# A change to a kernel

A Trainium2 kernel in Tile for eight cores. Each change is traced through the code before it is run; then its result is given, and at the end why.

## The inputs

From the reference program:

~~~python
D_MODEL = 2048
BATCH = 1
SEQ = 256
DEPTH = 1
PLE_DIM = 256
D_FF = ((8 * D_MODEL // 3 + 255) // 256) * 256
MIX_WIDTH = D_MODEL
GDN_HEAD_DIM = 128
GDN_WIDTH = MIX_WIDTH // 2
GDN_HEADS = GDN_WIDTH // GDN_HEAD_DIM
SSM_HEAD_DIM = 64
SSM_WIDTH = MIX_WIDTH - GDN_WIDTH
SSM_HEADS = SSM_WIDTH // SSM_HEAD_DIM
SSM_GROUPS = 2
SSM_STATE = 128
CONV_K = 4
CHUNK = 64
EPS = 1e-6
GDN_QKV_DIM = 3 * GDN_WIDTH
SSM_XBC_DIM = SSM_WIDTH + 2 * SSM_GROUPS * SSM_STATE
IN_SIZES = (GDN_QKV_DIM, GDN_WIDTH, GDN_HEADS, GDN_HEADS, SSM_WIDTH, SSM_XBC_DIM, SSM_HEADS)
IN_DIM = sum(IN_SIZES)
IN_SPLITS = tuple(int(s) for s in np.cumsum(IN_SIZES)[:-1])
kernel_name = 'hybrid_gdn_ssd_macaron_block'
~~~

The reference program's inputs, by name, type and shape, before any split over the cores:

~~~text
x: bfloat16 [1, 256, 2048]
p: bfloat16 [1, 1, 256, 256]
ffn1_norm: bfloat16 [1, 2048]
ffn1_w_gate: bfloat16 [1, 2048, 5632]
ffn1_w_up: bfloat16 [1, 2048, 5632]
ffn1_w_down: bfloat16 [1, 5632, 2048]
mix_norm: bfloat16 [1, 2048]
w_in: bfloat16 [1, 2048, 6688]
gdn_conv_w: bfloat16 [1, 4, 3072]
gdn_a_log: bfloat16 [1, 8]
gdn_dt_bias: bfloat16 [1, 8]
gdn_out_norm: bfloat16 [1, 128]
ssm_conv_w: bfloat16 [1, 4, 1536]
ssm_conv_b: bfloat16 [1, 1536]
ssm_a_log: bfloat16 [1, 16]
ssm_dt_bias: bfloat16 [1, 16]
ssm_d: bfloat16 [1, 16]
ssm_out_norm: bfloat16 [1, 1024]
w_out: bfloat16 [1, 2048, 2048]
ffn2_norm: bfloat16 [1, 2048]
ffn2_w_gate: bfloat16 [1, 2048, 5632]
ffn2_w_up: bfloat16 [1, 2048, 5632]
ffn2_w_down: bfloat16 [1, 5632, 2048]
ple_norm: bfloat16 [1, 2048]
ple_w_gate: bfloat16 [1, 2048, 2048]
ple_w_proj: bfloat16 [1, 256, 2048]
ple_post_norm: bfloat16 [1, 2048]
final_norm: bfloat16 [2048]
~~~

## The kernel

This version passes the check below.

~~~python
import concourse.bass as bass
from concourse import mybir
C = ("core_a", "core_b", "hbm")
BF = mybir.dt.bfloat16
F32 = mybir.dt.float32
I32 = mybir.dt.int32
ALU = mybir.AluOpType
ACT = mybir.ActivationFunctionType
G = [list(range(8))]
EPS = 1e-6
def input_shard_spec():
    return {
        "ffn1_w_gate": (None, None, C),
        "ffn1_w_up": (None, None, C),
        "ffn1_w_down": (None, C, None),
        "ffn2_w_gate": (None, None, C),
        "ffn2_w_up": (None, None, C),
        "ffn2_w_down": (None, C, None),
        "ple_w_gate": (None, None, C),
        "ple_w_proj": (None, None, C),
        "gdn_a_log": (None, C),
        "gdn_dt_bias": (None, C),
        "ssm_a_log": (None, C),
        "ssm_dt_bias": (None, C),
        "ssm_d": (None, C),
        "ssm_out_norm": (None, C),
    }
def kernel(tc, ins, outs):
    nc = tc.nc
    pools = []
    def pool(name, bufs=1, psum=False):
        p = (tc.psum_pool if psum else tc.sbuf_pool)(name=name, bufs=bufs)
        pools.append(p)
        return p.__enter__()
    cst = pool("cst")
    wp = pool("wp")
    act = pool("act")
    wk = pool("wk", bufs=2)
    w1 = pool("w1", bufs=1)
    acc = pool("acc", bufs=3, psum=True)
    sma = pool("sma", bufs=3, psum=True)
    smb = pool("smb", bufs=2, psum=True)
    half = [0]
    tf = pool("tf", bufs=3)
    bg = pool("bg", bufs=4)
    def accp(shape=(128, 512), dt=F32):
        return acc.tile(list(shape), dt, name="accp")
    def smp(shape=(128, 512), dt=F32):
        return (sma, smb)[half[0]].tile(list(shape), dt, name=f"smp{half[0]}")
    mm = nc.tensor.matmul
    nc.scalar.preload_act_table_set("natural_log_exp_and_others")
    V = nc.vector
    S = nc.scalar
    P = nc.gpsimd
    bias = cst.tile([128, 4], F32, name="bias")
    for i, v in enumerate((1.0, EPS, 128.0 * EPS * EPS)):
        V.memset(bias[:, i:i + 1], v)
    one, eps, eps2 = (bias[:, i:i + 1] for i in range(3))
    def rsq(out, in_, alpha, beta=eps):
        S.activation(out, in_, ACT.Ln, scale=alpha, bias=beta)
        S.activation(out, out, ACT.Exp, scale=-0.5)
    def sigmoid(out, in_, final=None, scale=None):
        n = out.shape[0]
        if scale is None:
            V.tensor_scalar(out=out, in0=in_, scalar1=-43.0, scalar2=None, op0=ALU.max)
        else:
            V.tensor_scalar(out=out, in0=in_, scalar1=scale, scalar2=-43.0, op0=ALU.mult, op1=ALU.max)
        S.activation(out, out, ACT.Exp, scale=-1.0)
        S.activation(out, out, ACT.Ln, bias=one[0:n])
        S.activation(out if final is None else final, out, ACT.Exp, scale=-1.0)
    wca = cst.tile([128, 6, 256], BF, name="wca")
    def load_wca(i, n):
        src = ins[n][:] if n == "final_norm" else ins[n][0]
        return nc.sync.dma_start(out=wca[:, i, :], in_=src.rearrange("(c f) -> c f", f=256).unsqueeze(1).to_broadcast([8, 16, 256]))
    wq, wdmas, consts = [], [], []
    def wload(out, in_):
        wq.append((out, in_))
    depth = [3]
    gate = [None, 0]
    def issue(n, after=None):
        if after:
            gate[:] = [after, depth[0]]
        for _ in range(min(n, len(wq))):
            out, in_ = wq.pop(0)
            d = nc.sync.dma_start(out=out, in_=in_)
            deps = [w.ins.name for w in wdmas[-depth[0]:][:1]] if len(wdmas) >= depth[0] else []
            if gate[1]:
                gate[1] -= 1
                deps.append(gate[0])
            for dep in deps:
                tc.add_manual_dep(d.ins, dep, mybir.DependencyInfo(mybir.DependencyClass.Sync, mybir.DependencyReason.DATA), reason="pace")
            wdmas.append(d)
            if len(wdmas) > 2:
                for _ in range(2):
                    if consts:
                        d = consts.pop(0)()
                        if gate[1]:
                            tc.add_manual_dep(d.ins, gate[0], mybir.DependencyInfo(mybir.DependencyClass.Sync, mybir.DependencyReason.DATA), reason="pace")
    def load_gu(l):
        tiles = []
        g, u = ins[f"ffn{l}_w_gate"][0], ins[f"ffn{l}_w_up"][0]
        t0 = wp.tile([128, 16, 512], BF, name="gu0")
        t1 = wp.tile([128, 16, 896], BF, name="gu1")
        def load(t, c, src, o, n, kk):
            for k in range(0, 16, kk):
                wload(t[:, k:k + kk, c:c + n], src[k * 128:(k + kk) * 128, o:o + n].rearrange("(k p) f -> p k f", p=128))
        load(t0, 0, g, 0, 256, 8)
        load(t0, 256, u, 0, 256, 8)
        load(t1, 0, g, 256, 448, 4)
        load(t1, 512, u, 256, 384, 4)
        load(t1, 448, u, 640, 64, 8)
        return [t0, t1]
    def load_down(l):
        t = wp.tile([128, 6, 2048], BF, name="wd")
        d = ins[f"ffn{l}_w_down"][0]
        for k in range(5):
            wload(t[:, k, :], d[k * 128:(k + 1) * 128, :])
        wload(t[0:64, 5, :], d[640:704, :])
        return t
    gu1 = load_gu(1)
    wd1 = load_down(1)
    pid_s = nc.sync.partition_id()
    xo = act.tile([128, 2, 256], BF, name="xo")
    for h in range(2):
        nc.sync.dma_start(out=xo[:, h, :],
                          in_=ins["x"][0, bass.ds(pid_s * 16 + h * 128, 16), :].rearrange("a (c f) -> c a f", f=256))
    load_wca(0, "ffn1_norm")
    issue(2)
    rows2 = cst.tile([32, 128], BF, name="rows2")
    cb = cst.tile([1, 3, 128], BF, name="cb")
    sc = cst.tile([128, 8], BF, name="sc")
    p_in = act.tile([128, 2, 256], BF, name="p_in", tag="t_p")
    wpj = wk.tile([128, 2, 256], BF, name="wpj", tag="sg")
    gs = pid_s // 4
    hsl, gsl = bass.ds(pid_s * 128, 128), bass.ds(gs * 128, 128)
    scw = ins["ssm_conv_w"][0]
    D = nc.sync.dma_start
    consts += [
        lambda: D(out=p_in[:], in_=ins["p"][0, 0].rearrange("(h p) f -> p h f", p=128)),
        lambda: D(out=wpj[:], in_=ins["ple_w_proj"][0].rearrange("(k p) f -> p k f", p=128)),
    ]
    for c0, n, w in ((0, "gdn_a_log", 1), (1, "ssm_a_log", 2), (3, "gdn_dt_bias", 1), (4, "ssm_dt_bias", 2), (6, "ssm_d", 2)):
        consts.append(lambda c0=c0, n=n, w=w: D(out=sc[:, c0:c0 + w], in_=ins[n][0:1, :].to_broadcast([128, w])))
    consts += [
        lambda: load_wca(4, "ple_post_norm"),
        lambda: load_wca(1, "mix_norm"),
        lambda: D(out=rows2[12:16, :], in_=scw[:, hsl]),
        lambda: D(out=rows2[24:25, :], in_=ins["ssm_out_norm"][:, :]),
        lambda: D(out=rows2[25:26, :], in_=ins["gdn_out_norm"][:, :]),
    ]
    for s_ in range(3):
        consts.append(lambda s_=s_: D(out=rows2[s_ * 4:s_ * 4 + 4, :], in_=ins["gdn_conv_w"][0][:, s_ * 1024:(s_ + 1) * 1024][:, hsl]))
    for s_ in range(2):
        consts.append(lambda s_=s_: D(out=rows2[16 + s_ * 4:20 + s_ * 4, :], in_=scw[:, 1024 + s_ * 256:1280 + s_ * 256][:, gsl]))
    consts += [
        lambda: D(out=cb[0:1, 0, :], in_=ins["ssm_conv_b"][:, hsl]),
        lambda: D(out=cb[0:1, 1, :], in_=ins["ssm_conv_b"][:, 1024:1280][:, gsl]),
        lambda: D(out=cb[0:1, 2, :], in_=ins["ssm_conv_b"][:, 1280:1536][:, gsl]),
        lambda: load_wca(2, "ffn2_norm"),
        lambda: load_wca(3, "ple_norm"),
        lambda: load_wca(5, "final_norm"),
    ]
    win = wp.tile([128, 16, 1056], BF, name="win", tag="win")
    W = ins["w_in"][0]
    wcols = [(0, pid_s * 128), (1, pid_s * 128 + 1024), (2, pid_s * 128 + 2048), (3, pid_s * 128 + 5136),
             (4, gs * 128 + 6160), (5, gs * 128 + 6416), (7, pid_s * 128 + 4112), (6, pid_s * 128 + 3072)]
    wload(win[:, :, 1024:1040], W[:, 4096:4112].rearrange("(k p) f -> p k f", p=128))
    wload(win[:, :, 1040:1056], W[:, 6672:6688].rearrange("(k p) f -> p k f", p=128))
    for i, o in wcols:
        for k in (0, 8):
            wload(win[:, k:k + 8, i * 128:(i + 1) * 128],
                  W[k * 128:(k + 8) * 128, bass.ds(o, 128)].rearrange("(k p) f -> p k f", p=128))
    wo = wp.tile([128, 2, 2048], BF, name="wo")
    for i in range(2):
        wload(wo[:, i, :], ins["w_out"][0][bass.ds(pid_s * 128 + i * 1024, 128), :])
    gu2 = load_gu(2)
    wd2 = load_down(2)
    wpl = wp.tile([128, 16, 256], BF, name="wpl", tag="win")
    for k in (0, 8):
        wload(wpl[:, k:k + 8, :], ins["ple_w_gate"][0][k * 128:(k + 8) * 128, :].rearrange("(k p) f -> p k f", p=128))
    identf = cst.tile([128, 128], F32, name="identf")
    V.memset(identf[:], 1.0)
    P.affine_select(out=identf[:], in_=identf[:], pattern=[[-1, 128]], compare_op=ALU.is_equal, fill=0.0, base=0, channel_multiplier=1)
    e16 = cst.tile([128, 16], F32, name="e16")
    V.tensor_reduce(out=e16[:], in_=identf[:].rearrange("p (r a) -> p a r", a=16), axis=mybir.AxisListType.X, op=ALU.add)
    e16f = cst.tile([128, 8, 16], F32, name="e16f")
    V.tensor_copy(e16f[:], e16[:].unsqueeze(1).to_broadcast([128, 8, 16]))
    ident = cst.tile([128, 128], BF, name="ident")
    V.tensor_copy(ident[:], identf[:])
    sel = cst.tile([128, 8, 8, 16], BF, name="sel")
    def late_constants1():
        V.memset(rows2[:], 0.0)
        V.memset(sel[:], 0.0)
        V.memset(ones[:], 1.0)
        V.memset(onesf[:], 1.0)
        V.memset(msk[:], 1.0)
        V.memset(cin[:, :, 0:3], 0.0)
        V.memset(bia4[:], 0.0)
        for c in range(8):
            V.tensor_copy(sel[:, c, c, :], e16[:])
        V.memset(um[:], 1.0)
        P.affine_select(out=um[:], in_=um[:], pattern=[[1, 128]], compare_op=ALU.is_ge, fill=0.0, base=0, channel_multiplier=-1)
        V.tensor_scalar(out=mneg[:, 0, :], in0=um[:], scalar1=-1.0, scalar2=1e30, op0=ALU.add, op1=ALU.mult)
        V.tensor_scalar(out=mneg[:, 1, :], in0=um[:], scalar1=1e30, scalar2=None, op0=ALU.mult)
        for i, n in ((0, 16), (1, 32), (2, 64)):
            nb = 128 // n
            P.affine_select(out=msk[:, i, :], in_=msk[:, i, :], pattern=[[-n, nb], [0, n]], compare_op=ALU.is_ge, fill=0.0, base=0, channel_multiplier=1)
            P.affine_select(out=msk[:, i, :], in_=msk[:, i, :], pattern=[[n, nb], [0, n]], compare_op=ALU.is_ge, fill=0.0, base=n - 1, channel_multiplier=-1)
        for i in (3, 2, 1):
            V.tensor_sub(msk[:, i, :], msk[:, i, :], msk[:, i - 1, :])
    def late_constants2():
        for j, o in ((0, pid_v), (1, pid_v * 2 + 16), (2, pid_v * 2 + 17)):
            V.tensor_copy(selm[:, j:j + 1], identf[0:32, bass.ds(o, 1)])
        V.tensor_scalar(out=selm[:, 3:4], in0=identf[0:32, bass.ds(pid_v + 8, 1)], scalar1=-1.0, scalar2=None, op0=ALU.mult)
        ps = smp((128, 32), BF)
        nc.tensor.transpose(ps[:], rows2[:], ident[0:32, 0:32])
        V.tensor_copy(pc[:], ps[:])
        for i in range(24):
            P.tensor_scalar(out=dg[:, i, :], in0=ident[:], scalar1=pc[:, i:i + 1], scalar2=0.0, op0=ALU.mult, op1=ALU.add)
        V.tensor_copy(scf[:], sc[:])
        V.tensor_copy(bia4[:, 0:3], sc[:, 3:6])
        S.activation(nega[:], scf[:, 0:3], ACT.Exp)
        V.tensor_scalar(out=nega[:], in0=nega[:], scalar1=-1.0, scalar2=None, op0=ALU.mult)
        for r in range(2):
            V.tensor_copy(dsk[r * 64:(r + 1) * 64, :], scf[r * 64:(r + 1) * 64, 6 + r:7 + r])
    ones = cst.tile([128, 128], BF, name="ones")
    onesf = cst.tile([1, 128], F32, name="onesf")
    um = cst.tile([128, 128], F32, name="um")
    mneg = cst.tile([128, 2, 128], F32, name="mneg")
    msk = cst.tile([128, 4, 128], BF, name="msk")
    selm = cst.tile([32, 4], F32, name="selm")
    pc = cst.tile([128, 32], F32, name="pc")
    dg = cst.tile([128, 24, 128], BF, name="dg")
    scf = cst.tile([128, 8], F32, name="scf")
    bia4 = cst.tile([128, 4], F32, name="bia4")
    nega = cst.tile([128, 3], F32, name="nega")
    dsk = cst.tile([128, 1], F32, name="dsk")
    cin = cst.tile([128, 6, 259], BF, name="cin")
    def bcast(out, in_, stream, **pat):
        with tc.collective(replica_groups=G, shared_outs=[out], sems=1, stream=stream) as cc:
            cc.remote_dma_broadcast_einops(out, in_, remote_sem=cc.sems[0], **pat)
            cc.wait_inc(cc.sems[0], 16, acquire=[out])
    def val(g):
        while True:
            try:
                next(g)
            except StopIteration as e:
                return e.value
    def sumsq(h_ap, n=1):
        ss = wk.tile([128, n], F32, name=f"ss{n}")
        for i in range(n):
            junk = wk.tile([128, 256], BF, name="junk")
            S.activation(junk[:], h_ap if n == 1 else h_ap[:, i, :], ACT.Square, accum_out=ss[:, i:i + 1])
        yield
        pt = smp((128, n))
        mm(pt[:], e16f[:].rearrange("p r a -> p (r a)"), ss[:], start=True, stop=True)
        rstd = wk.tile([128, n], F32, name=f"rstd{n}")
        rsq(rstd[:], pt[:], 1.0 / 2048)
        return rstd
    last = [None]
    def norm_ag(hc, ni, h, dst):
        rstd = val(sumsq(hc))
        y = wk.tile([128, 256], BF, name="y")
        V.scalar_tensor_tensor(out=y[:], in0=hc, scalar=rstd[:], in1=wca[:, ni, :], op0=ALU.mult, op1=ALU.mult)
        yield
        half[0] = h
        pt = smp((128, 2, 128), BF)
        for hh in range(2):
            nc.tensor.transpose(pt[:, hh, :], y[:, hh * 128:(hh + 1) * 128], ident[:])
        own = wk.tile([128, 16, 16], BF, name="own")
        last[0] = V.tensor_copy(own[:].rearrange("p (c hh) a -> p hh c a", hh=2), pt[:].rearrange("p hh (c a) -> p hh c a", a=16))
        bcast(dst[:, h], own[:], "AB"[h], repeat="R p k a -> S p R k a")
    def norm_ag2(hc, ni, dst):
        rstd = val(sumsq(hc, 2))
        own = wk.tile([128, 2, 16, 16], BF, name="own2", tag="dec")
        for h in range(2):
            y = wk.tile([128, 256], BF, name="y")
            V.scalar_tensor_tensor(out=y[:], in0=hc[:, h, :], scalar=rstd[:, h:h + 1], in1=wca[:, ni, :], op0=ALU.mult, op1=ALU.mult)
            pt = smp((128, 2, 128), BF)
            for hh in range(2):
                nc.tensor.transpose(pt[:, hh, :], y[:, hh * 128:(hh + 1) * 128], ident[:])
            cp = V.tensor_copy(own[:, h].rearrange("p (c hh) a -> p hh c a", hh=2), pt[:].rearrange("p hh (c a) -> p hh c a", a=16))
            bcast(dst[:, h], own[:, h], "AB"[h], repeat="R p k a -> S p R k a")
        return cp
    def ffn(gu, yT, halves, hid, fts):
        h0, n = halves[0], len(halves)
        N = 128 * n
        tsl = slice(h0 * 128, h0 * 128 + N)
        def rhs(kt):
            if n == 2:
                return yT[:, :, :, kt, :].rearrange("p h r a -> p (h r) a")
            return yT[:, h0, :, kt, :]
        for ft in fts:
            t, o, uo = (gu[0], ft * 128, 256 + ft * 128) if ft < 2 else (gu[1], (ft - 2) * 128, 256 + ft * 128)
            if ft < 5:
                pgu = accp((128, 2, N)) if n == 1 else accp((128, 2, 256))
                for s in range(2):
                    c = uo if s else o
                    if n == 2 and ft == 0 and s == 0:
                        for hv in range(2):
                            for kt in range(16):
                                mm(pgu[:, s, hv * 128:(hv + 1) * 128], t[:, kt, c:c + 128], yT[:, hv, :, kt, :], start=kt == 0, stop=kt == 15)
                    else:
                        for kt in range(16):
                            mm(pgu[:, s, :], t[:, kt, c:c + 128], rhs(kt), start=kt == 0, stop=kt == 15)
                    if s == 0:
                        yield
                pg, pu, M = pgu[:, 0, :], pgu[:, 1, :], 128
            else:
                pgu = accp((128, N))
                for kt in range(16):
                    mm(pgu[:], t[:, kt, 384:512], rhs(kt), start=kt == 0, stop=kt == 15)
                pg, pu, M = pgu[0:64, :], pgu[64:128, :], 64
            th = tf.tile([128, 256], F32, name="th", tag="tf")
            sigmoid(th[0:M, 0:N], pg)
            V.tensor_tensor(out=th[0:M, 0:N], in0=th[0:M, 0:N], in1=pg, op=ALU.mult)
            V.tensor_tensor(out=hid[0:M, ft, tsl], in0=th[0:M, 0:N], in1=pu, op=ALU.mult)
            yield
    def partial(h, n, ops, part):
        po = accp()
        for i, (l, r) in enumerate(ops):
            mm(po[:], l, r, start=i == 0, stop=i == len(ops) - 1)
        if n % 2:
            last[0] = V.tensor_copy(part[:, n * 512:(n + 1) * 512], po[:])
        else:
            S.copy(part[:, n * 512:(n + 1) * 512], po[:])
    def send(part, rc, c, h):
        bcast(rc[:, c], part[:, c], "AB"[h], rearrange="R (S a) f -> S (R a) f")
    def new_part():
        return bg.tile([128, 2048], BF, name="part", tag="big")
    def reduce_norm(rc, scale, hold, hnew, ni, h, dst):
        half[0] = h
        pr = smp((128, 256))
        for c in range(8):
            mm(pr[:], sel[:, c].rearrange("p c a -> p (c a)"), rc[:, c * 256:(c + 1) * 256], start=c == 0, stop=c == 7)
        V.scalar_tensor_tensor(out=hnew, in0=pr[:], scalar=scale, in1=hold, op0=ALU.mult, op1=ALU.add)
        yield
        half[0] = h
        yield from norm_ag(hnew, ni, h, dst)
    def warm(n):
        pw = accp()
        for _ in range(n):
            mm(pw[:], ident[:], wd2[:, 0, 0:512], start=True, stop=True)
    def run(g):
        for _ in g:
            pass
    un = act.tile([128, 2, 256], F32, name="un")
    ur = act.tile([128, 2, 256], BF, name="ur", tag="t_p")
    def ple1():
        pT = wk.tile([128, 2, 2, 128], BF, name="pT", tag="dec")
        pt = smp((128, 2, 2, 128), BF)
        for k in range(2):
            for h in range(2):
                nc.tensor.transpose(pt[:, k, h, :], p_in[:, h, k * 128:(k + 1) * 128], ident[:])
        V.tensor_copy(pT[:], pt[:])
        yield
        uo = wk.tile([128, 2, 256], BF, name="uo", tag="dec")
        pu = smp((128, 2, 256))
        for h in range(2):
            for k in range(2):
                mm(pu[:, h, :], pT[:, k, h, :], wpj[:, k, :], start=k == 0, stop=k == 1)
        S.copy(uo[:], pu[:])
        bcast(ur[:], uo[:], "B", rearrange="R (S a) h f -> S (R a) h f")
    def ple2():
        ru = yield from sumsq(ur[:], 2)
        for h in range(2):
            V.scalar_tensor_tensor(out=un[:, h, :], in0=ur[:, h, :], scalar=ru[:, h:h + 1], in1=wca[:, 4, :], op0=ALU.mult, op1=ALU.mult)
    Sg = act.tile([128, 128], BF, name="Sg")
    Ss = act.tile([128, 128], BF, name="Ss")
    h2 = act.tile([128, 2, 256], F32, name="h2")
    st = [{}, {}]
    h1 = act.tile([128, 2, 256], F32, name="h13")
    yT2 = act.tile([128, 2, 8, 16, 16], BF, name="yTb")
    def scalars(h):
        pz = smp((32, 128))
        for kt in range(16):
            mm(pz[:], win[:, kt, 1024:1056], yT2[:, h, :, kt, :], start=kt == 0, stop=kt == 15)
            if kt == 7:
                yield
        abT = w1.tile([32, 128], F32, name="abT")
        V.tensor_copy(abT[:], pz[:])
        yield
        pab = smp((128, 4))
        mm(pab[:], abT[:], selm[:], start=True, stop=True)
        yield
        xi = wk.tile([128, 4], F32, name="xi")
        V.tensor_tensor(out=xi[:], in0=pab[:], in1=bia4[:], op=ALU.add)
        sp = wk.tile([128, 4], F32, name="sp")
        V.scalar_tensor_tensor(out=sp[:], in0=xi[:], scalar=-1.0, in1=xi[:], op0=ALU.mult, op1=ALU.min)
        S.activation(sp[:], sp[:], ACT.Exp)
        S.activation(sp[:], sp[:], ACT.Ln, bias=one)
        V.scalar_tensor_tensor(out=sp[:], in0=xi[:], scalar=0.0, in1=sp[:], op0=ALU.max, op1=ALU.add)
        bet = wk.tile([128, 1], F32, name="bet")
        S.activation(bet[:], sp[:, 3:4], ACT.Exp, scale=-1.0)
        g3 = wk.tile([128, 3], F32, name="g3")
        V.tensor_tensor(out=g3[:], in0=sp[:, 0:3], in1=nega[:], op=ALU.mult)
        g3b = tf.tile([128, 3, 128], F32, name="g3b", tag="tf")
        V.tensor_copy(g3b[:], g3[:].unsqueeze(2).to_broadcast([128, 3, 128]))
        pgc = smp((128, 4, 128))
        for r in range(3):
            mm(pgc[:, r, :], g3b[:, r, :], um[:], start=True, stop=True)
        mm(pgc[:, 3, 0:3], um[:], g3[:], start=True, stop=True)
        yield
        gc = wk.tile([128, 3], F32, name="gc")
        V.tensor_copy(gc[:], pgc[:, 3, 0:3])
        aT = tf.tile([128, 4, 128], F32, name="aT", tag="tf")
        for r, q, m in ((3, 0, 1), (0, 0, 0), (1, 1, 0), (2, 2, 0)):
            V.scalar_tensor_tensor(out=aT[:, r, :], in0=pgc[:, q, :], scalar=gc[:, q:q + 1], in1=mneg[:, m, :], op0=ALU.subtract, op1=ALU.add)
        dec = wk.tile([128, 4, 128], BF, name="dec")
        S.activation(dec[:, 3, :], aT[:, 3, :], ACT.Exp, scale=-1.0)
        S.activation(dec[:, 0:3, :], aT[:, 0:3, :], ACT.Exp)
        ex = wk.tile([128, 3], F32, name="ex")
        eR = None
        if h == 0:
            V.tensor_tensor(out=ex[:], in0=pgc[:, 0:3, 127], in1=gc[:], op=ALU.subtract)
            S.activation(ex[:], ex[:], ACT.Exp)
        else:
            S.activation(ex[:], gc[:], ACT.Exp)
            eR = w1.tile([128, 3, 128], BF, name="eR")
            S.activation(eR[:], pgc[:, 0:3, :], ACT.Exp)
        st[h].update(dt=sp, bet=bet, dec=dec, ex=ex, eR=eR)
    def proj(h, b):
        pp = accp((128, 3, 128))
        for i in range(3):
            f = b * 3 + i
            for kt in range(16):
                mm(pp[:, i, :], win[:, kt, f * 128:(f + 1) * 128], yT2[:, h, :, kt, :], start=kt == 0, stop=kt == 15)
                if kt % 8 == 7:
                    yield
        S.copy(cin[:, b * 3:b * 3 + 3, 3 + h * 128:131 + h * 128], pp[:])
    def conv(h, b):
        pcv = smp((128, 3, 128))
        for i in range(3):
            f = b * 3 + i
            for t in range(4):
                mm(pcv[:, i, :], dg[:, f * 4 + t, :], cin[:, f, h * 128 + t:h * 128 + t + 128], start=t == 0, stop=t == 3 and b == 0)
            if b == 1:
                mm(pcv[:, i, :], cb[0:1, i, :], ones[0:1, :], start=False, stop=True)
            if i < 2:
                yield
        th = tf.tile([128, 3, 128], F32, name="thc", tag="tf")
        sigmoid(th[:], pcv[:])
        o = wk.tile([128, 3, 128], BF, name=f"s2{b}")
        V.tensor_tensor(out=o[:], in0=th[:], in1=pcv[:], op=ALU.mult)
        st[h]["AB"[b]] = o
        yield
    def gates(h):
        pz = accp((128, 2, 128))
        for i in (1, 0):
            for kt in range(16):
                mm(pz[:, i, :], win[:, kt, (6 + i) * 128:(7 + i) * 128], yT2[:, h, :, kt, :], start=kt == 0, stop=kt == 15)
                if kt % 8 == 7:
                    yield
        sg = wk.tile([128, 2, 128], F32, name="sg", tag="sg")
        sigmoid(sg[:], pz[:])
        V.tensor_tensor(out=sg[:], in0=sg[:], in1=pz[:], op=ALU.mult)
        st[h]["sg"] = sg
    def gdn1(h):
        d = st[h]
        sA, dec, ex, bet = d["A"], d["dec"], d["ex"], d["bet"]
        sq = wk.tile([128, 2, 128], BF, name="sq")
        V.tensor_tensor(out=sq[:, 1, :], in0=sA[:, 1, :], in1=sA[:, 1, :], op=ALU.mult)
        pn = smp((128, 1))
        mm(pn[:], sq[:, 1, :], ones[:, 0:1], start=True, stop=True)
        pk = smp((128, 2, 128))
        mm(pk[:], sA[:, 1, :], sA[:, 0:2, :], start=True, stop=True)
        pT2 = (accp if h else smp)((128, 2, 128), BF)
        nc.tensor.transpose(pT2[:, 0, :], sA[:, 1, :], ident[:])
        nc.tensor.transpose(pT2[:, 1, :], sA[:, 2, :], ident[:])
        yield
        rk = wk.tile([128, 1], F32, name="rk")
        rsq(rk[:], pn[:], 1.0)
        beta = wk.tile([128, 2], F32, name="beta")
        V.tensor_scalar(out=beta[:, 0:1], in0=bet[:], scalar1=rk[:], scalar2=rk[:], op0=ALU.mult, op1=ALU.mult)
        L = wk.tile([128, 128], BF, name="L")
        V.scalar_tensor_tensor(out=L[:], in0=pk[:, 1, :], scalar=beta[:, 0:1], in1=dec[:, 3, :], op0=ALU.mult, op1=ALU.mult)
        V.tensor_scalar(out=beta[:, 1:2], in0=bet[:], scalar1=rk[:], scalar2=None, op0=ALU.mult)
        d.update(sq=sq, beta=beta, L=L, pk=pk, pT2=pT2)
    def gdn2(h):
        d = st[h]
        sA, dec, ex, beta, sq, pk = d["A"], d["dec"], d["ex"], d["beta"], d["sq"], d["pk"]
        QT = wk.tile([128, 128], BF, name="QT")
        V.tensor_tensor(out=QT[:], in0=pk[:, 0, :], in1=dec[:, 0, :], op=ALU.mult)
        pT2 = d["pT2"]
        kd = wk.tile([128, 128], BF, name="kd")
        if h == 0:
            V.tensor_scalar(out=kd[:], in0=pT2[:, 0, :], scalar1=ex[:, 0:1], scalar2=None, op0=ALU.mult)
        else:
            V.tensor_scalar(out=kd[:], in0=pT2[:, 0, :], scalar1=ex[:, 0:1], scalar2=beta[:, 0:1], op0=ALU.mult, op1=ALU.mult)
        vb = wk.tile([128, 128], BF, name="vb")
        V.tensor_scalar(out=vb[:], in0=pT2[:, 1, :], scalar1=beta[:, 1:2], scalar2=None, op0=ALU.mult)
        V.scalar_tensor_tensor(out=sq[:, 0, :], in0=sA[:, 0, :], scalar=128.0 * 128.0 * EPS, in1=sA[:, 0, :], op0=ALU.mult, op1=ALU.mult)
        d.update(QT=QT, kd=kd, vb=vb)
        if h == 1:
            qd = w1.tile([128, 128], BF, name="qd")
            V.tensor_tensor(out=qd[:], in0=sA[:, 0, :], in1=d["eR"][:, 0, :], op=ALU.mult)
            d["qd"] = qd
    def ssm1(h):
        d = st[h]
        sB, dec, ex, dt, sg = d["B"], d["dec"], d["ex"], d["dt"], d["sg"]
        pT2 = smp((128, 2, 128), BF)
        nc.tensor.transpose(pT2[:, 0, :], sB[:, 0, :], ident[:])
        if h == 0:
            nc.tensor.transpose(pT2[:, 1, :], sB[:, 1, :], ident[:])
        xt = wk.tile([128, 2, 64], BF, name="xt")
        V.tensor_copy(xt[:].rearrange("p r f -> p (r f)"), pT2[:, 0, :])
        if h == 0:
            Bt = w1.tile([128, 128], BF, name="Bt")
            V.tensor_copy(Bt[:], pT2[:, 1, :])
            xd = w1.tile([128, 2, 64], BF, name="xd")
            for r in range(2):
                V.tensor_scalar(out=xd[:, r, :], in0=pT2[:, 0, r * 64:(r + 1) * 64], scalar1=ex[:, 1 + r:2 + r], scalar2=dt[:, 1 + r:2 + r], op0=ALU.mult, op1=ALU.mult)
        pcb = smp((128, 128))
        mm(pcb[:], sB[:, 1, :], sB[:, 2, :], start=True, stop=True)
        yield
        M = wk.tile([128, 2, 128], BF, name="M")
        for r in range(2):
            V.scalar_tensor_tensor(out=M[:, r, :], in0=dec[:, 1 + r, :], scalar=dt[:, 1 + r:2 + r], in1=pcb[:], op0=ALU.mult, op1=ALU.mult)
        py = smp((128, 128))
        if h == 1:
            Cd = w1.tile([128, 2, 128], BF, name="Cd")
            V.tensor_tensor(out=Cd[:], in0=d["eR"][:, 1:3, :], in1=sB[:, 2, :].unsqueeze(1).to_broadcast([128, 2, 128]), op=ALU.mult)
        for r in range(2):
            rr = slice(r * 64, (r + 1) * 64)
            mm(py[rr, :], xt[:, r, :], M[:, r, :], start=True, stop=h == 0)
            if h == 1:
                mm(py[rr, :], Ss[:, rr], Cd[:, r, :], start=False, stop=True)
        if h == 0:
            pst = smp((128, 128))
            mm(pst[:], Bt[:], xd[:].rearrange("p r f -> p (r f)"), start=True, stop=True)
            S.copy(Ss[:], pst[:])
        yield
        yo = wk.tile([128, 128], F32, name="yo")
        V.scalar_tensor_tensor(out=yo[:], in0=sB[:, 0, :], scalar=dsk[:], in1=py[:], op0=ALU.mult, op1=ALU.add)
        V.tensor_tensor(out=yo[:], in0=yo[:], in1=sg[:, 1, :], op=ALU.mult)
        y2 = wk.tile([128, 128], BF, name="y2")
        S.activation(y2[:], yo[:], ACT.Square)
        pyy = smp((1, 128))
        mm(pyy[:], ones[:, 0:1], y2[:], start=True, stop=True)
        sr = w1.tile([1, 128], F32, name="sr")
        V.tensor_copy(sr[:], pyy[:])
        qa = bg.tile([1, 8, 128], F32, name="qa", tag="big")
        bcast(qa[:], sr[:], "AB"[h], repeat="R p f -> S p R f")
        d.update(yo=yo, qa=qa)
        yield
    def ssm2(h):
        d = st[h]
        yo, qa = d["yo"], d["qa"]
        gq = w1.tile([1, 128], F32, name="gq")
        V.tensor_reduce(out=gq[:], in_=qa[:, bass.ds((pid_v // 4) * 4, 4), :].rearrange("p r f -> p f r"), axis=mybir.AxisListType.X, op=ALU.add)
        prs = smp((128, 128))
        mm(prs[:], onesf[:], gq[:], start=True, stop=True)
        rs = tf.tile([128, 128], F32, name="rs", tag="tf")
        rsq(rs[:], prs[:], 1.0 / 512)
        yS = wk.tile([128, 128], BF, name="yS")
        V.scalar_tensor_tensor(out=yS[:], in0=yo[:], scalar=pc[:, 24:25], in1=rs[:], op0=ALU.mult, op1=ALU.mult)
        d["yS"] = yS
        yield
    def inverse(h):
        d = st[h]
        L = d["L"]
        pP = smp((128, 128), BF)
        nc.tensor.transpose(pP[:], L[:], ident[:])
        yield
        PP = wk.tile([128, 2, 128], BF, name=f"PP{h}")
        V.tensor_tensor(out=PP[:, 1, :], in0=L[:], in1=msk[:, 0, :], op=ALU.mult)
        V.tensor_tensor(out=PP[:, 0, :], in0=pP[:], in1=msk[:, 0, :], op=ALU.mult)
        pq = smp((128, 4, 128))
        mm(pq[:, 2, :], PP[:, 1, :], PP[:, 0, :], start=True, stop=True)
        mm(pq[:, 3, :], PP[:, 0, :], PP[:, 1, :], start=True, stop=True)
        yield
        X = wk.tile([128, 2, 128], BF, name=f"X{h}")
        V.tensor_tensor(out=X[:], in0=ident[:].unsqueeze(1).to_broadcast([128, 2, 128]), in1=PP[:], op=ALU.subtract)
        PP = wk.tile([128, 2, 128], BF, name=f"PP{h}")
        V.tensor_copy(PP[:], pq[:, 2:4, :])
        Lm = wk.tile([128, 3, 128], BF, name="Lm")
        for k in range(3):
            pq = smp((128, 4, 128))
            if k < 2:
                mm(pq[:, 2, :], PP[:, 1, :], PP[:, 0, :], start=True, stop=True)
                mm(pq[:, 3, :], PP[:, 0, :], PP[:, 1, :], start=True, stop=True)
            mm(pq[:, 0, :], X[:, 1, :], PP[:, 0, :], start=True, stop=True)
            mm(pq[:, 1, :], PP[:, 0, :], X[:, 1, :], start=True, stop=True)
            yield
            if k < 2:
                PP = wk.tile([128, 2, 128], BF, name=f"PP{h}")
                S.copy(PP[:], pq[:, 2:4, :])
            Xn = wk.tile([128, 2, 128], BF, name=f"X{h}")
            V.tensor_tensor(out=Xn[:], in0=pq[:, 0:2, :], in1=X[:], op=ALU.add)
            X = Xn
            V.tensor_tensor(out=Lm[:, k, :], in0=msk[:, k + 1, :], in1=L[:], op=ALU.mult)
        for l in range(1, 4):
            pY = smp((128, 128))
            mm(pY[:], Lm[:, l - 1, :], X[:, 0, :], start=True, stop=True)
            yield
            Y = wk.tile([128, 128], BF, name="Y")
            S.copy(Y[:], pY[:])
            px = smp((128, 2, 128))
            mm(px[:, 0, :], X[:, 1, :], Y[:], start=True, stop=True)
            nx = 2 if l < 3 else 1
            if nx == 2:
                mm(px[:, 1, :], Y[:], X[:, 1, :], start=True, stop=True)
            yield
            Xn = wk.tile([128, 2, 128], BF, name=f"X{h}")
            V.tensor_tensor(out=Xn[:, 0:nx, :], in0=X[:, 0:nx, :], in1=px[:, 0:nx, :], op=ALU.subtract)
            X = Xn
        d["XT"] = X
    def gdn3(h):
        d = st[h]
        XT, vb, kd, QT, sg, sq = d["XT"][:, 0, :], d["vb"], d["kd"], d["QT"], d["sg"], d["sq"]
        u = wk.tile([128, 128], BF, name="u")
        pu_ = smp((128, 128))
        po = smp((128, 128))
        if h == 0:
            mm(pu_[:], XT, vb[:], start=True, stop=True)
            yield
            V.tensor_copy(u[:], pu_[:])
            mm(po[:], u[:], QT[:], start=True, stop=True)
            pS = smp((128, 128))
            mm(pS[:], kd[:], u[:], start=True, stop=True)
            yield
            S.copy(Sg[:], pS[:])
        else:
            pw = smp((128, 128))
            mm(pw[:], kd[:], XT, start=True, stop=True)
            yield
            nw = w1.tile([128, 128], BF, name="nw")
            V.tensor_scalar(out=nw[:], in0=pw[:], scalar1=-1.0, scalar2=None, op0=ALU.mult)
            mm(pu_[:], XT, vb[:], start=True, stop=False)
            mm(pu_[:], nw[:], Sg[:], start=False, stop=True)
            mm(po[:], Sg[:], d["qd"][:], start=True, stop=False)
            yield
            V.tensor_copy(u[:], pu_[:])
            mm(po[:], u[:], QT[:], start=False, stop=True)
            yield
        so = wk.tile([128, 128], BF, name="so")
        S.activation(so[:], po[:], ACT.Square)
        og = tf.tile([128, 128], F32, name="og", tag="tf")
        V.scalar_tensor_tensor(out=og[:], in0=po[:], scalar=pc[:, 25:26], in1=sg[:, 0, :], op0=ALU.mult, op1=ALU.mult)
        pso = smp((128, 128))
        mm(pso[:], ones[:], sq[:, 0, :], start=True, stop=False)
        mm(pso[:], ones[:], so[:], start=False, stop=True)
        yield
        ro = tf.tile([128, 128], F32, name="ro", tag="tf")
        rsq(ro[:], pso[:], 1.0 / 128, eps2)
        oG = wk.tile([128, 128], BF, name="oG")
        V.tensor_tensor(out=oG[:], in0=og[:], in1=ro[:], op=ALU.mult)
        d["oG"] = oG
    def out_proj(h):
        d = st[h]
        part = new_part()
        for n in range(4):
            c = slice(n * 512, (n + 1) * 512)
            partial(h, n, [(d["yS"][:], wo[:, 1, c]), (d["oG"][:], wo[:, 0, c])], part)
            if n % 2:
                yield
        rc[h] = bg.tile([128, 2048], BF, name="rc", tag="big")
        send(part, rc[h], slice(0, 2048), h)
    def downs(wd, hid, h, pieces=1):
        part = new_part()
        hs = slice(h * 128, (h + 1) * 128)
        def mms(po, n, fts):
            for ft in fts:
                K = 64 if ft == 5 else 128
                mm(po[:], hid[0:K, ft, hs], wd[0:K, ft, n * 512:(n + 1) * 512], start=ft == 0, stop=ft == 5)
        def out(po, n):
            c = slice(n * 512, (n + 1) * 512)
            if n == 3:
                m = n * 512 + 256
                S.copy(part[:, m:m + 256], po[:, 256:512])
                last[0] = V.tensor_copy(part[:, m - 256:m], po[:, 0:256])
            elif n % 2:
                V.tensor_copy(part[:, c], po[:])
            else:
                S.copy(part[:, c], po[:])
        p0, p1 = accp(), accp()
        mms(p0, 0, range(5))
        mms(p1, 1, range(4))
        yield
        mms(p0, 0, (5,))
        out(p0, 0)
        mms(p1, 1, (4, 5))
        out(p1, 1)
        t = bg.tile([128, 2048], BF, name="rc", tag="big")
        if pieces == 2:
            send(part, t, slice(0, 1024), h)
        yield
        for n in (2, 3):
            po = accp()
            mms(po, n, range(6))
            out(po, n)
            if n == 2:
                yield
        send(part, t, slice(1024 * (pieces - 1), 2048), h)
        rc[h] = t
        yield
    def ple_norm(h):
        hnew = h3[:, h, :]
        pr = smp((128, 256))
        for c in range(8):
            mm(pr[:], sel[:, c].rearrange("p c a -> p (c a)"), rc[h][:, c * 256:(c + 1) * 256], start=c == 0, stop=c == 7)
        V.scalar_tensor_tensor(out=hnew, in0=pr[:], scalar=0.5, in1=h2[:, h, :], op0=ALU.mult, op1=ALU.add)
        y = wk.tile([128, 256], BF, name="y")
        V.tensor_tensor(out=y[:], in0=hnew, in1=wca[:, 3, :], op=ALU.mult)
        yield
        pt = smp((128, 2, 128), BF)
        for hh in range(2):
            nc.tensor.transpose(pt[:, hh, :], y[:, hh * 128:(hh + 1) * 128], ident[:])
        own = wk.tile([128, 16, 16], BF, name="own")
        V.tensor_copy(own[:].rearrange("p (c hh) a -> p hh c a", hh=2), pt[:].rearrange("p hh (c a) -> p hh c a", a=16))
        bcast(yT4[:, h], own[:], "AB"[h], repeat="R p k a -> S p R k a")
        rstd = yield from sumsq(hnew)
        rt = wk.tile([128, 1], F32, name="rt")
        bcast(rt[:], rstd[:], "AB"[h], rearrange="R (S a) f -> S (R a) f")
        st[h]["rt"] = rt
        yield
    def ple_gate(h):
        pg = accp((128, 2, 128))
        tp = tf.tile([128, 2, 128], F32, name="tp", tag="tf")
        for i in range(2):
            for kt in range(16):
                mm(pg[:, i, :], wpl[:, kt, i * 128:(i + 1) * 128], yT4[:, h, :, kt, :], start=kt == 0, stop=kt == 15)
            (S.copy if i == 0 else V.tensor_copy)(tp[:, i, :], pg[:, i, :])
            if i == 0:
                yield
        yield
        ptg = smp((128, 256))
        for i in range(2):
            nc.tensor.transpose(ptg[:, i * 128:(i + 1) * 128], tp[:, i, :], identf[:])
        gb = wk.tile([128, 256], BF, name="gb", tag="s20")
        if h == 0:
            tg = tf.tile([128, 256], F32, name="tg", tag="tf")
            sigmoid(tg[:], ptg[:], gb[:], st[h]["rt"][:])
        else:
            S.activation(gb[:], ptg[:], ACT.Sigmoid, scale=st[h]["rt"][:])
            nc.scalar.preload_act_table_set("natural_log_exp_and_others")
        gr = wk.tile([128, 256], BF, name="gr", tag="s21")
        bcast(gr[:], gb[:], "AB"[h], rearrange="R (S a) f -> S (R a) f")
        yield
        h4 = tf.tile([128, 256], F32, name="h4", tag="tf")
        V.tensor_tensor(out=h4[:], in0=gr[:], in1=un[:, h, :], op=ALU.mult)
        V.tensor_tensor(out=h4[:], in0=h4[:], in1=h3[:, h, :], op=ALU.add)
        rf = yield from sumsq(h4[:])
        fo = wk.tile([128, 256], BF, name="fo", tag="own")
        V.scalar_tensor_tensor(out=fo[:], in0=h4[:], scalar=rf[:], in1=wca[:, 5, :], op0=ALU.mult, op1=ALU.mult)
        fa = bg.tile([128, 8, 256], BF, name="fa", tag="big")
        bcast(fa[:], fo[:], "AB"[h], repeat="R p f -> S p R f")
        for r in range(8):
            e = (nc.sync, nc.scalar, nc.gpsimd)[r % 3] if h else nc.sync
            e.dma_start(out=outs[0][0, h * 128 + r * 16:h * 128 + r * 16 + 16, :].rearrange("a (c f) -> c a f", f=256), in_=fa[:, r, :])
    rc = [None, None]
    def on(h, *gens):
        for g in gens:
            while True:
                half[0] = h
                try:
                    next(g)
                except StopIteration:
                    break
                yield
    def step(g):
        next(g)
        yield
    def take(g, n=1):
        for _ in range(n):
            if next(g, g) is g:
                return False
        return True
    def call(f, *a):
        f(*a)
        yield from ()
    def chain(*gens):
        for g in gens:
            yield from g
    def renorm(h, scale, hold, hnew, ni, dst):
        yield from reduce_norm(rc[h], scale, hold[:, h, :], hnew[:, h, :], ni, h, dst)
    h3 = act.tile([128, 2, 256], F32, name="h13")
    yT1 = act.tile([128, 2, 8, 16, 16], BF, name="yTa")
    hid1 = act.tile([128, 6, 256], BF, name="hid")
    with tc.manual_schedule(engines={mybir.EngineType.PE}):
        cp = norm_ag2(xo, 0, yT1)
        pid_v = nc.vector.partition_id()
        late_constants1()
        issue(20, after=cp.ins.name)
        depth[0] = 2
        issue(6)
        run(ffn(gu1, yT1, (0, 1), hid1, (0,)))
        g, f1 = ple1(), ffn(gu1, yT1, (0, 1), hid1, (1,))
        take(g)
        take(f1)
        run(g)
        run(f1)
        run(ffn(gu1, yT1, (0, 1), hid1, (2, 3)))
        g = ple2()
        next(g)
        run(ffn(gu1, yT1, (0,), hid1, (4, 5)))
        fB = ffn(gu1, yT1, (1,), hid1, (4, 5))
        take(fB)
        run(on(0, downs(wd1, hid1, 0)))
        run(g)
        issue(3, after=last[0].ins.name)
        run(fB)
        gA = on(0, renorm(0, 0.5, xo, h1, 1, yT2))
        dB = on(1, downs(wd1, hid1, 1))
        take(dB)
        take(gA)
        take(dB)
        take(gA)
        take(dB)
        run(gA)
        issue(3, after=last[0].ins.name)
        run(dB)
        issue(6, after=last[0].ins.name)
        late_constants2()
        gB = on(1, renorm(1, 0.5, xo, h1, 1, yT2))
        sA_, sB_ = on(0, scalars(0)), on(1, scalars(1))
        p00, p01, p10, p11 = (on(h, proj(h, b)) for h in range(2) for b in range(2))
        c00, c01, c10, c11 = (on(h, conv(h, b)) for h in range(2) for b in range(2))
        z0, z1 = on(0, gates(0)), on(1, gates(1))
        s10, s11 = on(0, ssm1(0)), on(1, ssm1(1))
        s20, s21 = on(0, ssm2(0)), on(1, ssm2(1))
        mA = on(0, gdn1(0), call(gdn2, 0), inverse(0), gdn3(0))
        oA, oB = on(0, out_proj(0)), on(1, out_proj(1))
        mB = on(1, gdn1(1), call(gdn2, 1), inverse(1), gdn3(1))
        def warms():
            while True:
                warm(2)
                yield
        wm = warms()
        def seq(*gs):
            for g in gs:
                take(g)
        seq(sA_, sA_, p00, p00, p00, p00, p00, p00, p00, gB, sA_, p01, p01, c00, c00, c00, gB, p01, p01, p01, gB, sA_, p01, p01, z0, z0)
        issue(16, after=last[0].ins.name)
        seq(sA_, mA, z0, z0, z0, mA, c01, c01, mA, c01, sB_, mA, sB_, p10, mA, p10, sB_, p10, mA, p10, s10, mA, p10, p10, p10,
            mA, s10, sB_, mA, c10, c10, c10, sB_, mA, s10, p11, mA, p11, p11, mA, mB, p11, mA, p11, mA, mB, p11, p11, s20, mA, mB, z1)
        run(mA)
        seq(s20, mB, z1, oA, mB, c11, oA, mB, c11)
        run(oA)
        yT3 = act.tile([128, 2, 8, 16, 16], BF, name="yTa")
        hid2 = act.tile([128, 6, 256], BF, name="hid")
        yT4 = act.tile([128, 2, 8, 16, 16], BF, name="yTb")
        gA = on(0, renorm(0, 1.0, h1, h2, 2, yT3))
        fA = on(0, ffn(gu2, yT3, (0,), hid2, range(6)), downs(wd2, hid2, 0))
        seq(mB, c11, mB, z1, mB, z1, gA, z1, mB, wm, gA, s11, wm, mB, wm, gA, s11, wm, mB, wm, mB, wm, s11, wm, mB)
        run(gA)
        issue(len(wq), after=last[0].ins.name)
        fill = fA
        seq(wm, fA, mB, fA, mB, fA, s21, fA)
        run(s21)
        run(mB)
        take(fA)
        while take(oB):
            take(fill)
        take(fill, 3)
        gB = on(1, renorm(1, 1.0, h1, h2, 2, yT3))
        while take(gB):
            take(fill)
        run(fill)
        fB = on(1, ffn(gu2, yT3, (1,), hid2, range(6)), downs(wd2, hid2, 1, 2))
        gA, eA = on(0, ple_norm(0)), on(0, ple_gate(0))
        for g, n in ((fB, 3), (gA, 1), (fB, 1), (gA, 1), (fB, 1), (gA, 9), (fB, 6), (eA, 2), (fB, 1), (eA, 1), (fB, 9), (eA, 9)):
            take(g, n)
        warm(2)
    with tc.manual_schedule(engines={mybir.EngineType.PE, mybir.EngineType.Activation}):
        gB, eB = on(1, ple_norm(1)), on(1, ple_gate(1))
        take(gB)
        warm(3)
        take(gB)
        run(gB)
        nc.scalar.preload_act_table_set("sigmoid_and_others")
        warm(8)
        run(eB)
    for p in reversed(pools):
        p.__exit__(None, None, None)
~~~

## The check

Each version is built for the chip and then run in the instruction-level simulator with its race detector on. The run must end, and the outputs must be finite and agree with the reference within bounds. A version can fail by a data race, a semaphore race, a deadlock, NaN or inf, wrong values, a read of memory that it has not written, or a refusal by the build. The simulator fills memory that was never written with NaN and refuses most reads of bytes that still belong to an earlier tile. Tile gives a tile its slot at its first write; tiles of one tag take their slots in the order in which the code first writes them, while other ready work may be reordered; a deadlock over slots is found when the kernel is built.

## Change 1, to the kernel above

~~~diff
--- before.py
+++ after.py
@@ -90,7 +90,7 @@
             for dep in deps:
                 tc.add_manual_dep(d.ins, dep, mybir.DependencyInfo(mybir.DependencyClass.Sync, mybir.DependencyReason.DATA), reason="pace")
             wdmas.append(d)
-            if len(wdmas) > 2:
+            if len(wdmas) > 4:
                 for _ in range(2):
                     if consts:
                         d = consts.pop(0)()
@@ -340,7 +340,7 @@
     def warm(n):
         pw = accp()
         for _ in range(n):
-            mm(pw[:], ident[:], wd2[:, 0, 0:512], start=True, stop=True)
+            mm(pw[:], ident[:], wo[:, 0, 0:512], start=True, stop=True)
     def run(g):
         for _ in g:
             pass
@@ -783,14 +783,14 @@
         late_constants1()
         issue(20, after=cp.ins.name)
         depth[0] = 2
-        issue(6)
+        issue(3)
         run(ffn(gu1, yT1, (0, 1), hid1, (0,)))
-        g, f1 = ple1(), ffn(gu1, yT1, (0, 1), hid1, (1,))
+        g, f1 = ple1(), ffn(gu1, yT1, (0, 1), hid1, (1, 2, 3))
+        take(f1, 2)
         take(g)
         take(f1)
         run(g)
         run(f1)
-        run(ffn(gu1, yT1, (0, 1), hid1, (2, 3)))
         g = ple2()
         next(g)
         run(ffn(gu1, yT1, (0,), hid1, (4, 5)))
@@ -798,7 +798,7 @@
         take(fB)
         run(on(0, downs(wd1, hid1, 0)))
         run(g)
-        issue(3, after=last[0].ins.name)
+        issue(4, after=last[0].ins.name)
         run(fB)
         gA = on(0, renorm(0, 0.5, xo, h1, 1, yT2))
         dB = on(1, downs(wd1, hid1, 1))
@@ -808,9 +808,9 @@
         take(gA)
         take(dB)
         run(gA)
-        issue(3, after=last[0].ins.name)
+        issue(2, after=last[0].ins.name)
         run(dB)
-        issue(6, after=last[0].ins.name)
+        issue(7, after=last[0].ins.name)
         late_constants2()
         gB = on(1, renorm(1, 0.5, xo, h1, 1, yT2))
         sA_, sB_ = on(0, scalars(0)), on(1, scalars(1))
~~~

### Trace

1. The diff, hunk by hunk.
   - `issue`: the threshold for popping `consts` goes from `len(wdmas) > 2` to `> 4`. This touches the small constant tiles and the `gate` edges on them.
   - `warm`: the moving operand goes from `wd2[:, 0, 0:512]` to `wo[:, 0, 0:512]`. The output is still an `accp` tile.
   - `issue(6)` becomes `issue(3)`.
   - `f1` covers fts (1, 2, 3), `take(f1, 2)` precedes the first `take(g)`, and the separate (2, 3) run goes. This touches PE order, the `accp` slots, `smp0` and `hid1`.
   - Three later calls change: 3 to 4, 3 to 2, and 6 to 7.

2. The queue `wq`, counted.
   - `load_gu(1)` gives 2 + 2 + 4 + 4 + 2 = 14 entries (0–13), and `load_down(1)` gives 6 (14–19).
   - `win` has 2 + 8·2 = 18 (20–37), and `wo` has 2 (38, 39).
   - `gu2` has 14 (40–53), `wd2` has 6 (54–59), and `wpl` has 2 (60, 61). The total is 62.

3. The issue calls, run by hand.
   - Before: 2, 22, 28, 31, 34, 40, 56, 62.
   - After: 2, 22, 25, 29, 31, 38, 54, 62.
   - So `issue(7)` ends exactly with the last `win` entry. `wo` moves into `issue(16)`, which now covers 38–53: both `wo` rows and all of `gu2`. All of `wd2` goes into `issue(len(wq))`.

4. Is any `win` column read before its load is traced? `scalars` reads columns 1024:1056 (20, 21). `proj(h, 0)` reads f 0–2 (22–27), `proj(h, 1)` reads f 3–5 (28–33), and `gates` reads f 7 and 6 (34–37). The first reader is `seq(sA_, sA_, p00, ...)`, which comes after `issue(7, ...)`. Entry 37 is traced by then, so Tile sees every write before its read.

5. Is `wo` read before its load? Its readers are `out_proj`, first taken as `oA` after `run(mA)`, and now `warm`. The first `wm` take is in the seq that starts `mB, c11, mB, z1`. Both follow `issue(16, ...)`, where entries 38 and 39 are popped first. Entry 38 writes `wo[:, 0, :]`, 128 partitions by 2048 bf16, which covers columns 0:512. The first seq, before `issue(16)`, holds no `wm` and no `oA`. The read is of written bytes.

6. Is the new `warm` operand legal, and does it live long enough? `ident` and `wo` are both BF on 128 partitions, and 512 fp32 columns fill one 2 KiB bank, within the one-bank limit the Trainium skill states under PSUM. `wo` is the only tile of its tag in `wp`, so nothing takes its slot before the final `warm(8)`. The `pw` result is never read, as before.

7. `wd2` and `gu2` share the tags `wd`, `gu0` and `gu1` with the first FFN's tiles, one slot each. The old readers are all traced before `issue(16)`: `fB` and `dB` run to the end earlier. The first `gu2` reader is `fA`, whose first take is in `seq(wm, fA, ...)`, after `issue(len(wq), ...)`. The `wd2` reader is the `downs` later in `fA`. So the later loading of `wd2` still comes before every read. Moving `warm` off `wd2` also removes its only early reader, which would otherwise have come before entry 54 was issued.

8. Can the last issue deadlock? Its gate is `last[0]`, the copy in the half-0 `norm_ag` of `run(gA)`. That needs `rc[0]`, sent by `oA`, which needs `wo` from the previous issue, not `wd2` or `wpl`. `wpl` waits for `win` to be released. `gates(1)` has four yields and needs five takes: one ends the second seq, one is in `seq(s20, mB, z1, ...)`, and three are in the next. All are traced before the issue, so the edges run backwards only.

9. The `consts` threshold. There are 2 + 5 + 5 + 3 + 2 + 3 + 3 = 23 thunks, two per weight DMA. They were popped at counts 3–14 and are now popped at 5–16, all within `issue(20)`, which ends at 22. `p_in` and `wpj` come at count 5, and `load_wca(4, ...)` at count 8. Their readers, `ple1` and `ple2`, are later in the code.

10. Does a `gate` edge vanish? `issue(20, after=...)` sets `gate[1]` to 3. Counts 3, 4 and 5 decrement it to 2, 1 and 0. Formerly the thunks at counts 3 and 4 took the edge; now the first thunk is popped when `gate[1]` is 0, so none does. Those edges have reason "pace". `p_in`, `wpj` and `sc` are written first by their own DMAs, with no earlier writer to be ordered after. The `rows2` thunks, which follow `V.memset(rows2[:], 0.0)`, sit at index 9 on and were ungated before; Tile's write-after-write tracking on `rows2` orders them. The loss affects pacing only.

11. The PE order. `ffn` yields twice per ft when ft < 5. `take(f1, 2)` finishes ft 1, `take(g)` does the `p_in` transposes, and `take(f1)` does the gate half of ft 2. `run(g)` then does the `wpj` matmuls and the bcast, and `run(f1)` finishes ft 2 and ft 3. During `ple1` one `accp` tile of three is open, as before, while `ple1` uses `smp0` in its own pool. Could another group's start flag clear the open half's bits? Two live tiles never share a bank, and within `pgu` the s = 0 group is complete before s = 1 starts.

12. Does the new PE order wait in a circle? Fts 2 and 3 read `gu1[1]`, entries 4–13, whose DMAs depend on `cp` and on earlier weight DMAs, not on `ple1`. The transposes need `p_in`, issued at count 5, whose queue predecessors depend on `cp` only. The order of the bcasts on stream B (`norm_ag2`, `ple1`, later `downs`) is unchanged. `uo` reuses a `dec` slot after `own2`, as written, and its release does not depend on ft 2. No cycle appears.

13. The remaining gates. `issue(4, after=...)` follows `downs(wd1, hid1, 0)`, whose last `V.tensor_copy` sets `last[0]`; the gate covers two DMAs and the other two depend on `wdmas[-2]`. `issue(2, after=...)` uses the copy from `run(gA)` and spends both gate counts. `issue(7, after=...)` uses the n == 3 copy from `run(dB)`. `issue(3)` has no gate and `gate[1]` is 0. Each named instruction is already traced.

14. Forecast. No step found a fault. The riskiest new access is the `warm` read of `wo[:, 0, 0:512]`, closed by `issue(16, after=last[0].ins.name)`, which pops entry 38 first and before any `wm`. The remaining risk is an unexpected scheduling interaction from the changed sync queue order. A pass is expected.

Verdict before the run: it passes the check (chance of passing: 92 in 100).

### Result

The version passed the check.

## Why change 1 passed

A near version read memory that it had not written, or went out of bounds:

~~~text
concourse.bass_interp.WorkerFailure: Worker process crashed during simulation: 1 (exit code 1), 2 (exit code 1), 3 (exit code 1), 4 (exit code 1), 5 (exit code 1), 6 (exit code 1), 7 (exit code 1), 8 (exit code 1)
Worker 1 raised RuntimeError: Attempt to read data for sbuf tensor wd_150 (id: 21) accessed memory that's potentially conflicting with
- wd_132 (line 114, id: 10)
(The other workers' errors are in this exception's `raised`, and on stderr.)
~~~

From that version to this one:

~~~diff
--- before.py
+++ after.py
@@ -341,5 +341,5 @@
         pw = accp()
         for _ in range(n):
-            mm(pw[:], ident[:], wd2[:, 0, 0:512], start=True, stop=True)
+            mm(pw[:], ident[:], wo[:, 0, 0:512], start=True, stop=True)
     def run(g):
         for _ in g:
~~~

The place most likely to break is the operand of `warm`. Tile can order a read after a load only if the load stands earlier in the code, and a tile takes its slot at its first write.

In the queue, `win` is entries 20–37, `wo` 38–39, `gu2` 40–53 and `wd2` 54–59. With the new counts the totals run 2, 22, 25, 29, 31, 38, 54, 62. So `issue(16, after=last[0].ins.name)` ends at entry 53, and the row `wd2[:, 0, :]`, entry 54, is written only by `issue(len(wq), after=last[0].ins.name)`. The takes of `wm` in the seq that starts `mB, c11, mB, z1` come before that call.

The near version still read `wd2[:, 0, 0:512]` there. `wd1` and `wd2` share the tag `wd` with one slot in `wp`. The message names `wd_150` as read while its memory may conflict with `wd_132`; likely these are `wd2` and `wd1`.

`mm(pw[:], ident[:], wo[:, 0, 0:512], start=True, stop=True)` closes this: entry 38 is popped first in `issue(16, ...)`, before any `warm`. In the original kernel the total after `issue(16, ...)` was 56, so entry 54 was already loaded and the old operand was safe.

On a chip. No chip run of this version is shown, and a pass in the simulator leaves that open.

The trace in hindsight. The forecast was right. Steps 3, 5 and 7 decided it: the recounted totals end `issue(16, ...)` at 54, entry 38 precedes every `wm`, and `wd2` has no reader left before its load. Step 7 even foresaw the near version's fault.

Step 12 is false in "queue predecessors depend on `cp` only": with `depth[0]` at 3, the weight DMAs at counts 4 and 5 also carry edges to the first and second weight DMAs. These point backwards, so no circle follows. Step 8 places the gating copy in `run(gA)`, but that generator has two yields and the seq before it takes `gA` three times, so the copy is traced at the third take and `run(gA)` adds nothing; `last[0]` is the same copy either way.

The pass settles, for the simulator, the doubts about the edge dropped in step 10 and the reordered PE work of steps 11 and 12. No step rested on left-out lines.

To carry over. When the counts of a paced load queue are changed, recount which entry each `issue` call ends on and check that every reader, filler matmuls such as `warm` included, is traced after the entry that writes its operand.
